# A change to a kernel

A Trainium2 kernel in raw Bass. Each change is traced through the code before it is run; then its result is given, and at the end why.

## The inputs

From the reference program:

~~~python
D_MODEL = 1024
BATCH = 1
SEQ = 1024
DEPTH = 2
CHUNK = 64
Q_BLOCK = 128
RMS_EPS = 1e-6
N_BUCKETS = 32
MAX_DISTANCE = 128
A_HEADS = 4
A_HEAD_DIM = 64
A_V_DIM = 2 * A_HEAD_DIM
A_WIDTH = A_HEADS * A_V_DIM
B_HEADS = 8
B_HEAD_DIM = 64
B_WIDTH = B_HEADS * B_HEAD_DIM
IDX_HEADS = 8
IDX_DIM = 64
TOPK_MAX = 256
BIAS_HEADS = A_HEADS + B_HEADS
L0_WIDTH = A_WIDTH + B_WIDTH
L0_SIZES = (A_HEADS * 2 * A_HEAD_DIM, A_HEADS * 2 * A_HEAD_DIM, A_WIDTH,
            B_WIDTH, B_HEAD_DIM, B_HEAD_DIM,
            IDX_HEADS * IDX_DIM, IDX_DIM, IDX_HEADS,
            L0_WIDTH)
L0_COLS = sum(L0_SIZES)
C_HEADS = 16
C_NOPE = 64
C_ROPE = 32
C_V = 64
Q_LORA = 384
KV_LORA = 256
C_WIDTH = C_HEADS * C_V
ROPE_THETA = 10000.0
L1_SIZES = (Q_LORA, KV_LORA, C_ROPE, C_WIDTH)
L1_COLS = sum(L1_SIZES)
N_EVEN = (DEPTH + 1) // 2
N_ODD = DEPTH // 2
DEPTH_2 = 1
HEAD_DIM = 64
MIX_WIDTH = D_MODEL
ATTN_WIDTH = MIX_WIDTH // 2
FOURIER_WIDTH = MIX_WIDTH - ATTN_WIDTH
Q_PER_KV = 4
def setup_inputs(seed=0):
    out = dict(first_inputs(seed))
    for name, value in second_inputs(seed + 1).items():
        if name != "x":
            out[name + "_2"] = value
    return out
def setup_inputs(seed=0):
    import zlib
    import numpy as np
    out = dict(_drawn_inputs(seed))
    spreads = {}
    factors = {'e_norm': 3.543,
     'e_lam_k1': 5.14,
     'e_lam_q2': 5.408,
     'e_subln': 7.591,
     'o_norm': 8.0,
     'o_q_norm': 8.0,
     'o_kv_norm': 8.0,
     'final_norm': 2.769,
     'rel_bias_2': 4.604,
     'b_ada_2': 3.554,
     'norm_mix_g_2': 8.0,
     'norm_ffn_g_2': 8.0,
     'b_fourier_2': 8.0,
     'q_norm_g_2': 8.0,
     'k_norm_g_2': 8.0,
     'sink_2': 8.0}
    for name, (base, spread) in spreads.items():
        noise = np.random.default_rng([zlib.crc32(name.encode()), seed]).standard_normal(out[name].shape)
        drawn = base * np.exp(spread * noise) if base else spread * noise
        out[name] = __import__('jax').numpy.asarray(drawn.astype(out[name].dtype))
    for name, factor in factors.items():
        out[name] = (out[name] * factor).astype(out[name].dtype)
    return out
~~~

## The kernel

This version passes the check below. Parts that the changes do not touch are left out, as marked.

~~~python
import math
from contextlib import ExitStack
import numpy as np
import concourse.bass as bass
from concourse import mybir
F32 = mybir.dt.float32
F32R = mybir.dt.float32r
I32 = mybir.dt.int32
U32 = mybir.dt.uint32
ALU = mybir.AluOpType
ACT = mybir.ActivationFunctionType
AX = mybir.AxisListType
P = 128
SEQ = 1024
D = 1024
NB = SEQ // P
# ... lines 17 to 25 left out
C_HEADS, C_NOPE, C_ROPE, C_V = 16, 64, 32, 64
C_DIM = C_NOPE + C_ROPE
Q_LORA, KV_LORA = 384, 256
W_HEADS, W_KV, W_DIM = 8, 2, 64
EXPERTS, CAP, FF = 16, 128, 1024
REL_LEN, REL_ZERO = 512, 255
class Core:
    def __init__(self, nc, ctx):
        self.nc, self.ctx = nc, ctx
        self.scope = ctx
        self.taken = []
    def sb(self, name, shape, dtype=F32):
        return self.scope.enter_context(self.nc.sbuf_tensor(name, shape, dtype))
# ... lines 39 to 41 left out
    def lasting_sems(self, name, n):
        return [self.nc.alloc_semaphore(name=f"{name}{i}") for i in range(n)]
# ... lines 44 to 51 left out
class Chain:
    def __init__(self, core, name):
        self.sem, self.n, self.eng = core.sem(name), 0, None
# ... lines 55 to 62 left out
class Tables:
    def __init__(self, k, a, t, onehot, band):
        self.nc, self.a, self.t, self.onehot, self.band = k.nc, a, t, onehot, band
        self.tab1 = k.sb("tab1", [32, 12])
        self.tab2 = k.sb("tab2", [32, 8])
        self.far = k.sb("tab_far", [12, 1])
        self.lamv = k.sb("lamv", [P, 4, A_DIM])
        self.lamp = k.sb("lamp", [P, A_DIM])
        self.lamd = k.sb("lamd", [P, 4])
        self.in_, self.lam_in, self.pe_ = k.sem("tb_in"), k.sem("tb_lam_in"), k.sem("tb_pe")
        self.dot, self.ex, self.ready = k.sem("tb_dot"), k.sem("tb_exp"), k.sem("tb_rows")
        self.link = Chain(k, "tb_chain")
    def load(self, e):
        a, in_ = self.a, self.in_
        e.dma_start(self.t.ident[:], a["c_ident"]).then_inc(in_, 16)
# ... lines 78 to 112 left out
class Norm:
    BUFS = 3
    def __init__(self, k, tag, t, src, gain, hT, ndim=D, keep=None, banks=range(4), xbuf=None, junk=None):
        self.nc, self.t, self.src, self.gain, self.hT, self.ndim = k.nc, t, src, gain, hT, ndim
        self.keep, self.banks = keep, banks
        self.kc = ndim // P
        per = min(4, self.kc)
        self.parts = [(c, min(per, self.kc - c)) for c in range(0, self.kc, per)]
        self.NG = len(self.parts)
        if keep is None:
            self.xbuf = xbuf or [k.sb(f"{tag}_x{i}", [P, ndim]) for i in range(self.BUFS)]
            self.x_in = k.sems(f"{tag}_xin", self.BUFS)
        self.junk = k.sb(f"{tag}_junk", [P, ndim])[:] if junk is None else junk
        self.gcol = k.sb(f"{tag}_g", [P, self.kc])
        self.eps = k.sb(f"{tag}_eps", [P, 1])
        self.warm = k.sb(f"{tag}_warm", [P, 1])
        self.stat = k.sb(f"{tag}_stat", [P, 3, NB])
        self.g_in, self.eps_set = k.sem(f"{tag}_gin"), k.sem(f"{tag}_eps")
        self.squares = k.sem(f"{tag}_sq")
        self.root = k.sem(f"{tag}_root")
        self.scaled = k.sem(f"{tag}_scaled")
        self.turned, self.moved = k.sem(f"{tag}_turned"), k.sem(f"{tag}_moved")
        self.link = Chain(k, f"{tag}_chain")
    def X(self, b):
        return self.keep[:, b, :] if self.keep is not None else self.xbuf[b % self.BUFS][:]
    def load_gains(self, e):
        e.dma_start(self.gcol[:], self.gain).then_inc(self.g_in, 16)
    def load(self, e, b):
        last = b - self.BUFS
        if last >= 0:
            e.wait_ge(self.turned, (last + 1) * self.NG)
        e.dma_start(self.X(b), self.src[b * P:(b + 1) * P, :]).then_inc(self.x_in[b % self.BUFS], 16)
    def act(self, e, b):
# ... lines 146 to 150 left out
        if self.keep is None:
            e.wait_ge(self.x_in[b % self.BUFS], 16 * (b // self.BUFS + 1))
        col = slice(b, b + 1)
        self.nc.scalar.activation(self.junk, self.X(b), ACT.Square, accum_out=self.stat[:, 0, col]).then_inc(self.squares, 1)
# ... lines 155 to 160 left out
    def dve_steps(self, e):
        nc, link, stat = self.nc, self.link, self.stat
# ... lines 163 to 165 left out
        for b in range(NB):
            e.wait_ge(self.root, b + 1)
            link(nc.vector.reciprocal(stat[:, 2, b:b + 1], stat[:, 1, b:b + 1]))
            nc.vector.tensor_scalar(self.X(b), self.X(b), stat[:, 2, b:b + 1], None, ALU.mult).then_inc(self.scaled, 1)
# ... lines 170 to 173 left out
    def move(self, e, b):
        for i, (c, n) in enumerate(self.parts):
            g = b * self.NG + i
            e.wait_ge(self.turned, g + 1)
            self.nc.vector.tensor_tensor(self.hT[:, c:c + n, b * P:(b + 1) * P],
                                         self.t.ps[:, self.banks[g % len(self.banks)], 0:n * P].rearrange("p (c n) -> p c n", n=P),
                                         self.gcol[:, c:c + n].unsqueeze(2).broadcast_to([P, n, P]), ALU.mult).then_inc(self.moved, 1)
    def pe(self, e, b):
        e.wait_ge(self.scaled, b + 1)
        for i, (c, n) in enumerate(self.parts):
# ... lines 184 to 186 left out
            for j in range(n):
                last = self.nc.tensor.transpose(self.t.ps[:, self.banks[g % nb], j * P:(j + 1) * P],
                                                self.X(b)[:, (c + j) * P:(c + j + 1) * P], self.t.ident[:])
# ... lines 190 to 196 stand in the diff
        self.gcol = k.sb(f"{tag}_g", [P, KD])
        self.eps = k.sb(f"{tag}_eps", [P, 1])
        self.warm = k.sb(f"{tag}_warm", [P, 1])
        self.stat = k.sb(f"{tag}_stat", [P, 3, NB])
        self.g_in, self.eps_set, self.sums = k.sem(f"{tag}_gin"), k.sem(f"{tag}_eps"), k.sem(f"{tag}_sums")
        self.root, self.scaled = k.sem(f"{tag}_root"), k.sem(f"{tag}_scaled")
        self.turned, self.moved = k.sem(f"{tag}_turned"), k.sem(f"{tag}_moved")
        self.highs, self.done = k.sem(f"{tag}_highs"), k.sem(f"{tag}_lows")
        self.link = Chain(k, f"{tag}_chain")
    def X(self, b):
        return self.xbuf[b % len(self.xbuf)]
    def load_gains(self, e):
# ... lines 209 to 214 stand in the diff
    def act_roots(self, e):
        e.wait_ge(self.eps_set, 1)
        self.nc.scalar.activation(self.warm[:], self.eps[:], ACT.Sqrt)
        for i in range(2 if self.twice else 1):
            e.wait_ge(self.sums, i + 1)
            self.nc.scalar.activation(self.stat[:, 0, :], self.stat[:, 2, :] if i else self.t.sums[:, 0, 0:NB], ACT.Sqrt,
                                      bias=self.eps[:], scale=1.0 / D).then_inc(self.root, 1)
    def dve_roots(self, e):
        V, link, t, stat = self.nc.vector, self.link, self.t, self.stat
# ... lines 224 to 231 left out
        if not self.twice:
            link(V.reciprocal(stat[:, 1, :], stat[:, 0, :]))
        else:
            link(V.reciprocal(first, stat[:, 0, :]))
            link(V.tensor_tensor(stat[:, 2, :], first, first, ALU.mult))
            V.tensor_tensor(stat[:, 2, :], stat[:, 2, :], second, ALU.mult).then_inc(self.sums, 1)
            e.wait_ge(self.root, 2)
            link(V.reciprocal(stat[:, 1, :], stat[:, 0, :]))
            link(V.tensor_tensor(stat[:, 1, :], stat[:, 1, :], first, ALU.mult))
# ... lines 241 to 253 stand in the diff
        for i in range(self.NG):
            g = b * self.NG + i
            if g >= self.BANKS:
                e.wait_ge(self.moved, g - self.BANKS + 1)
            for j in range(4):
                c = 4 * i + j
                last = self.nc.tensor.transpose(self.t.ps[:, g % self.BANKS, j * P:(j + 1) * P], self.X(b)[:, c * P:(c + 1) * P],
                                                self.t.ident[:])
            last.then_inc(self.turned, 1)
    def dve_move(self, e, b):
        V, t, dst = self.nc.vector, self.t, self.whole[b % 2]
# ... lines 265 to 276 left out
    def act_high(self, e, b):
        e.wait_ge(self.moved, (b + 1) * self.NG)
        self.nc.scalar.activation(self.split[0][:, :, b * P:(b + 1) * P], self.whole[b % 2], ACT.Copy).then_inc(self.highs, 1)
    def dve_low(self, e, b):
        high, low = (x[:, :, b * P:(b + 1) * P] for x in self.split)
        e.wait_ge(self.highs, b + 1)
        self.nc.vector.tensor_tensor(low, self.whole[b % 2], high.bitcast(F32), ALU.subtract).then_inc(self.done, 1)
class RowSums:
    def __init__(self, k, tag, t, junk, x=None, gain=None, gain_in=None):
        self.nc, self.t, self.junk, self.x, self.gain, self.gain_in = k.nc, t, junk, x, gain, gain_in
        self.squared, self.weighted = k.sem(f"{tag}_rows_squared"), k.sem(f"{tag}_rows_weighted")
# ... lines 288 to 310 left out
    def dve(self, e, at, m):
        if self.gain is not None:
            e.wait_ge(self.gain_in, 16)
            e.wait_ge(at.y_done, m + 1)
            self.nc.vector.tensor_tensor(self.x(m), at.y[m % 2][:], self.gain, ALU.mult).then_inc(self.weighted, 1)
    def dve_half(self, e, at, i):
        m, c = NB - 1, slice(512 * i, 512 * i + 512)
        if self.gain is not None:
            e.wait_ge(*at.ended(i))
            self.nc.vector.tensor_tensor(self.x(m)[:, c], at.y[m % 2][:, c], self.gain[:, c], ALU.mult).then_inc(self.weighted, 1)
class Strip:
    def __init__(self, kind, n, loads, put, slot=None, tile=None, of=None):
        self.kind, self.n, self.loads, self.put, self.slot, self.tile, self.of = kind, n, loads, put, slot, tile, of
        self.wide = -(-n // P)
        self.groups = {"T": 2 * self.wide, "K": NB, "X": 2}[kind]
# ... lines 326 to 329 left out
class Projection:
    def __init__(self, k, tag, t, hT, kc, strips, wbuf, banks, norm=None, sequence=None):
        self.k, self.t, self.hT, self.kc, self.strips, self.w, self.banks = k, t, hT, kc, strips, wbuf, banks
        self.norm = norm
        self.w_in = k.sems(f"{tag}_win", len(wbuf))
        self.made = k.sem(f"{tag}_made")
        self.put = k.sem(f"{tag}_put")
        self.sequence = sequence or [(i, j) for i, s in enumerate(strips) for j in range(s.groups)]
        self.turn = {item: g for g, item in enumerate(self.sequence)}
        self.slot = [i % 2 if s.slot is None else s.slot for i, s in enumerate(strips)]
        self.end = [1 + max(self.turn[i, j] for j in range(s.groups)) for i, s in enumerate(strips)]
        self.loaded, self.free, seen, free = [], [], [0] * len(wbuf), [0] * len(wbuf)
        for s, slot, end in zip(strips, self.slot, self.end):
            seen[slot] += 16 * len(s.loads)
            self.loaded.append(seen[slot])
            self.free.append(free[slot])
            free[slot] = end
# ... lines 347 to 352 left out
    def sp(self, e, after=(), before=None):
# ... lines 354 to 365 left out
    def order(self):
# ... lines 367 to 381 left out
    def pe_group(self, e, i, j):
        nc, hT = self.k.nc, self.hT
# ... lines 384 to 419 left out
    def act_group(self, e, i, j):
        s, g = self.strips[i], self.turn[i, j]
        e.wait_ge(self.made, g + 1)
        s.put(e, s.at(j), self.t.ps[:, self.banks[g % len(self.banks)], 0:{"T": 512, "K": s.n, "X": 4 * s.n}[s.kind]]).then_inc(self.put, 1)
class SplitProjection(Projection):
    def __init__(self, k, tag, t, strips, wide, raw, banks, norm, high_at, sequence=None):
        high = [k.sb(f"{tag}_wh{i}", [P, KD, n], F32R) for i, n in enumerate(wide)]
        Projection.__init__(self, k, tag, t, None, KD, strips, high, banks, norm, sequence)
        self.raw, self.high_at = raw, high_at
        self.low = [k.sb(f"{tag}_wl{i}", [P, KD, n], F32R) for i, n in enumerate(wide)]
        self.raw_in, self.highs, self.lows = k.sems(f"{tag}_raw_in", 2), k.sem(f"{tag}_w_highs"), k.sem(f"{tag}_w_lows")
# ... lines 431 to 465 left out
    def dve_low_half(self, e, i, half):
# ... lines 467 to 469 left out
        self.k.nc.vector.tensor_tensor(self.low[slot][:, part, 0:n], self.raw[half][:, :, 0:n],
                                       self.w[slot][:, part, 0:n].bitcast(F32), ALU.subtract).then_inc(self.lows, 1)
# ... lines 472 to 478 stand in the diff
                self.dve_low_half(e, 0, b)
            norm.dve_low(e, b)
# ... lines 481 to 537 left out
class GateTurnedSpill:
    def __init__(self, k, tag, gateT_d, tile=None):
        self.nc = k.nc
        self.tile = tile or [k.sb(f"{tag}_g{i}", [P, 512])[:] for i in range(2)]
        self.ready = k.sem(f"{tag}_gready")
        self.stored = k.lasting_sems(f"{tag}_gst", 2)
        self.gateT_d = gateT_d
# ... lines 545 to 562 left out
class Map:
    def __init__(self, lhsT, rhs, width, adds, sink=None, stage=None):
        self.lhsT, self.rhs, self.width, self.adds, self.sink, self.stage = lhsT, rhs, width, adds, sink, stage
class Pair:
    def __init__(self, block, maps, values, chunk=None, joined=False, out=None, after=None):
        self.block, self.maps, self.values, self.chunk, self.joined = block, maps, values, chunk, joined
        self.out, self.after = out, after
        self.width = maps[0].width
        self.nk = self.width // P
        self.groups = [(c, min(4, self.nk - c)) for c in range(0, self.nk, 4)]
        self.sides = (0,) if joined else (0, 1)
class Turn:
    def __init__(self, n, engine, moved, slot, used):
        self.n, self.bank, self.engine, self.moved, self.slot, self.used = n, 4 + n % 2, engine, moved, slot, used
class PairAttention:
    def __init__(self, k, tag, t, pairs, scale, tiled, lhs_out, w_out, w_in, gate_in, add_end, q_ready=None, mover=None,
# ... lines 579 to 581 left out
        self.q_ready, self.gate, self.aside, self.heads, self.gain, self.gained = q_ready, gate, aside, heads, gain, gained
        self.per, self.sums, self.rows = len(pairs) // NB, sums, rows
        self.order = [pairs[i * self.per].block for i in range(NB)]
        mover = mover or (lambda side: "act")
        sb, sem = k.sb, k.sem
# ... lines 587 to 590 left out
        self.stat = sb(f"{tag}_stat", [P, 6, 8])
        self.y = tiles.get("y") or [sb(f"{tag}_y{i}", [P, D]) for i in range(2)]
        self.scored_by = k.sems(f"{tag}_scored", 2)
# ... lines 594 to 600 left out
        self.y_stored = k.lasting_sems(f"{tag}_y_stored", 2)
        self.end = self.y_half, 2 * (NB - 1)
        self.warm = sb(f"{tag}_warm", [P, 1])
# ... lines 604 to 610 left out
        for u, pair in enumerate(pairs):
# ... lines 612 to 618 left out
            if heads and u % self.per == heads + 2:
                moved["dve"] += 1
                before = [x.used for x in self.turns.values() if x.n == n - 4]
                self.turns[u, "mix"] = Turn(n, "dve", moved["dve"], None, before[0])
                n += 1
            if rows and u >= 2 * self.per and u % self.per == rows.TURN:
                for i in range(2):
                    moved["act"] += 1
                    before = [x.used for x in self.turns.values() if x.n == n - 4]
                    self.turns[u, "row", i] = Turn(n, "act", moved["act"], None, before[0])
                    n += 1
            elif rows and u >= 2 * self.per and u % self.per == rows.TURN + 1:
                moved["act"] += 1
                before = [x.used for x in self.turns.values() if x.n == n - 4]
# ... lines 633 to 651 left out
        n, at = divmod(u, self.per)
# ... lines 653 to 656 left out
    def pe_scores(self, e, *heads):
# ... lines 658 to 667 left out
        for c, side, u in sorted(todo):
# ... lines 669 to 671 left out
            if c1 == pair.width:
                last.then_inc(self.scored_by[side], 1)
# ... lines 674 to 781 left out
    def move(self, e, engine, u, g):
        pair = self.pairs[u]
        n = pair.groups[g][1] * P
        for side in pair.sides:
# ... lines 786 to 791 left out
            dst, src = self.pT[x.slot][:, 0:n], self.t.ps[:, x.bank, 0:n]
            if engine == "act":
                self.k.nc.scalar.activation(dst, src, ACT.Copy).then_inc(self.moved["act"], 1)
            else:
                self.k.nc.vector.tensor_copy(dst, src).then_inc(self.moved["dve"], 1)
    def act_exp(self, e, u, side):
# ... lines 798 to 804 left out
        nc.scalar.activation(self.p[2 * (u % 2) + side][:, 0:pair.width], self.S(u, side)[:, 0:pair.width], ACT.Exp,
                             bias=self.stat[:, 1, s], scale=self.scale,
                             accum_out=self.stat[:, 2, s]).then_inc(self.exped, 1)
    def act_y(self, e, pieces):
        nc, t = self.k.nc, self.t
        for n, h, c in pieces:
# ... lines 811 to 813 left out
            if n >= len(self.y) and h == 0:
                e.wait_ge(self.y_stored[n % 2], 16 * (n // 2))
            nc.scalar.activation(self.y[n % len(self.y)][:, h * 512:(h + 1) * 512], t.ps[:, 7, :], ACT.Copy).then_inc(self.y_half, 1)
    def act(self, e):
        self.k.nc.scalar.activation(self.warm[:], self.t.ident[:, 0:1], ACT.Exp)
        for _, nxt, cur in self.steps():
# ... lines 820 to 830 left out
            if self.sums and cur is not None and cur >= 2 * self.per and cur % self.per in (3, 5):
                if cur % self.per == 5 or self.sums.gain is not None:
                    self.sums.act(e, self, cur // self.per - 2, cur % self.per // 5)
        self.act_y(e, self.pieces(len(self.pairs) - 1))
# ... lines 835 to 840 stand in the diff
            self.rows.act_end(e, self)
    def dve_top(self, e, u, side):
        nc, link, st, pair = self.k.nc, self.link, self.stat, self.pairs[u]
        v = 2 * u + side
        m, s = pair.maps[side], slice(v % 8, v % 8 + 1)
        e.wait_ge(self.scored_by[side], u + 1)
# ... lines 847 to 895 left out
    def dve_out(self, e, u):
# ... lines 897 to 906 left out
        if pair.joined:
            s0 = slice(2 * u % 8, 2 * u % 8 + 1)
            i, part = pair.out
            nc.vector.tensor_scalar(self.mix[i][:, part], self.t.ps[:, 6, 0:P], self.stat[:, 5, s0], None, ALU.mult).then_inc(self.mixed, 1)
# ... lines 911 to 939 left out
    def load_gate(self, e, n, half, gateT_d):
# ... lines 941 to 946 left out
        e.dma_start(self.gate[:, c, :], gateT_d[self.order[n], :, c, :]).then_inc(self.gate_in[half], 16)
# ... lines 948 to 951 left out
    def store(self, e, n, dst):
        b = self.order[n]
        e.wait_ge(self.y_done, n + 1)
        e.dma_start(dst[b * P:(b + 1) * P, :], self.y[n % len(self.y)][:]).then_inc(self.y_stored[n % 2], 16)
# ... lines 956 to 963 left out
    def store_end(self, e, dst):
        b = self.order[NB - 1]
        e.wait_ge(*self.ended(1))
        e.dma_start(dst[b * P:(b + 1) * P, :], self.y[(NB - 1) % len(self.y)][:]).then_inc(self.y_stored[(NB - 1) % 2], 16)
    def stored(self, e):
        for i in range(2):
            e.wait_ge(self.y_stored[i], 16 * (NB // 2))
class RowLogits:
    TURN, COL, CONST = 2, 384, 256
    def __init__(self, k, a, t, gain, y):
        self.nc, self.t, self.a, self.gain, self.y = k.nc, t, a, gain, y
        self.wr, self.wg = k.sb("r_w", [P, KD, EXPERTS]), k.sb("r_wg", [P, KD, 32])
        self.parts = [k.sb(f"r_part{i}", [P, P]) for i in range(2)]
        self.pick = k.sb("r_pick", [P, EXPERTS])
        self.shift = k.sb("r_shift", [P, KD, P])
        self.rT = [k.sb(f"r_rT{i}", [P, KD, P]) for i in range(2)]
        self.junk, self.warm = k.sb("r_junk", [P, D]), k.sb("r_warm", [P, 1])
        self.g_in, self.ready, self.routed, self.squared = (k.sem(f"r_{n}") for n in ("g_in", "ready", "routed", "squared"))
        self.turned, self.act_moved, self.dve_moved = k.sem("r_turned"), k.sem("r_act_moved"), k.sem("r_dve_moved")
        self.link = Chain(k, "r_gain_chain")
# ... lines 984 to 986 left out
    def load(self, e):
        e.dma_start(self.wr[:], rows(self.a["w_router_2"][0])).then_inc(self.g_in, 16)
        e.dma_start(self.gain[:], self.a["norm_ffn_g_2_col"]).then_inc(self.g_in, 16)
    def dve_start(self, e):
# ... lines 991 to 998 left out
        V.tensor_tensor(self.wg[:, :, 0:EXPERTS], self.wr[:], self.gain[:].unsqueeze(2).broadcast_to([P, KD, EXPERTS]), ALU.mult).then_inc(self.ready, 1)
        V.tensor_copy(self.shift[:], t.mod[:, 3 * KD:4 * KD].unsqueeze(2).broadcast_to([P, KD, P])).then_inc(self.ready, 1)
# ... lines 1001 to 1045 left out
        last = at.last_pieces()
# ... lines 1047 to 1086 left out
    def act_end(self, e, at):
# ... lines 1088 to 1097 left out
        self.square(e, NB - 1, slice(512, D), NB)
# ... lines 1099 to 1106 left out
_at = 0
for _b in SEL_BLOCKS:
# ... lines 1109 to 1114 stand in the diff
        t.bias_rows = k.sb("bias_rows", [40, REL_LEN])
        qaT = k.sb("qaT", [P, A_HEADS, SEQ])
# ... lines 1117 to 1123 left out
        with ExitStack() as proj:
            k.scope = proj
            hT = k.sb("l0_hT", [P, KD, SEQ])
            layer0_project(k, a, t, proj, hT, qaT, kaT, va, qbT, kb, vw, sel, bias)
        return layer0_attend(k, a, t, qaT, kaT, va, qbT, kb, vw, sel, bias)
def layer0_project(k, a, t, scope, hT, qaT, kaT, va, qbT, kb, vw, sel, bias):
# ... lines 1130 to 1140 left out
    norm = Norm(k, "n0", t, a["x"][0], a["e_norm_col"], hT,
                xbuf=[bias[:, 4 * i:4 * i + 4, :].rearrange("p h n -> p (h n)") for i in range(3)])
# ... lines 1143 to 1182 left out
    with ExitStack() as s:
# ... lines 1184 to 1268 left out
        def _(e):
# ... lines 1270 to 1283 left out
            def top_k(b, rounds):
                width = (b + 1) * P
                score = sel[:, SEL_AT[b]:SEL_AT[b] + width]
                if rounds[0] == 0:
                    e.wait_ge(used, 8 * (SEL_BLOCKS.index(b) + 1))
# ... lines 1289 to 1305 left out
def layer0_attend(k, a, t, qaT, kaT, va, qbT, kb, vw, sel, bias):
    nc = k.nc
    with ExitStack() as scope:
        k.scope = scope
        wo = k.sb("l0_wo", [P, KD, D])
        xb = [k.sb(f"l0_xb{i}", [P, D]) for i in range(2)]
# ... lines 1312 to 1314 left out
        ms = k.sb("l0_ms", [P, 4, A_HEADS])
        w_in, gain_in = k.sem("l0_wo_in"), k.sem("l0_subln_in")
        x_in = k.sems("l0_x_in", 2)
# ... lines 1318 to 1323 stand in the diff
            part = at.mix[n % 2][:, h * A_V:(h + 1) * A_V]
            if n and h == 0:
# ... lines 1326 to 1334 left out
        def norm_a(e, n):
            V = nc.gpsimd
# ... lines 1337 to 1367 left out
        def add_end(e, n, y):
            e.wait_ge(x_in[n % 2], 16 * (n // 2 + 1))
            return nc.gpsimd.tensor_tensor(y[:], y[:], xb[n % 2][:], ALU.add)
# ... lines 1371 to 1376 stand in the diff
            e.dma_start(subln[:], a["e_subln"][0].unsqueeze(1), allow_slow_non_contiguous=True).then_inc(gain_in, 16)
            for half in range(2):
                at.load_gate(e, 0, half, t.gateT_d)
            e.dma_start(wo[:], rows(a["e_w_o"][0])).then_inc(w_in, 16)
            for n, b in enumerate(order):
                if n >= 2:
                    e.wait_ge(at.y_done, n - 1)
                e.dma_start(xb[n % 2][:], a["x"][0][b * P:(b + 1) * P, :]).then_inc(x_in[n % 2], 16)
                if n + 1 < NB:
                    for half in range(2):
# ... lines 1387 to 1392 stand in the diff
            at.pe(e)
        @block.scalar
# ... lines 1395 to 1397 left out
        def _(e):
            at.dve(e)
            e.wait_ge(x_in[(NB - 1) % 2], 16 * (NB // 2))
            at.dve_end(e, lambda y, c: nc.vector.tensor_tensor(y[:, c], t.ps[:, 7, :], xb[(NB - 1) % 2][:, c], ALU.add).then_inc(at.y_half, 1))
        @block.gpsimd
        def _(e):
            e.wait_ge(gain_in, 16)
            nc.gpsimd.tensor_scalar(subln[:], subln[:], 1.0 - LAM_INIT, None, ALU.mult).then_inc(gained, 1)
            for n in range(NB):
# ... lines 1407 to 1412 stand in the diff
    KQ, KK = Q_LORA // P, KV_LORA // P
    with ExitStack() as persist:
# ... lines 1415 to 1428 left out
        order = [NB - 1, *range(NB - 1)]
        q_in, q_stored = k.sems("l1_q_in", 2), k.sems("l1_qst", 2)
        layer1_heads(k, a, t, lat, qlT, klT, kT, v, wkv, wkv_in, order, rooms[3], q_in, q_stored)
        return layer1_attend(k, a, t, kT, v, order, gate, q_in, q_stored, *rooms)
def layer1_project(k, a, t, scope, lat, qlT, klT, raw, wkv, wkv_in, before):
    nc = k.nc
    k.scope = scope
# ... lines 1436 to 1444 stand in the diff
    nkv = Norm(k, "nkv", t, None, a["o_kv_norm_col"], klT, KV_LORA, lat[:, :, Q_LORA:Q_LORA + KV_LORA], junk=flat[1][:, 512:512 + KV_LORA])
    NK, NV, G0, G1 = range(4)
    pr = SplitProjection(k, "l1", t, [
        Strip("K", nl // 2, [(0, W[:, 0:nl // 2])], put_K(nc, lat, 0, nl // 2)),
        Strip("K", nl // 2, [(0, W[:, nl // 2:nl])], put_K(nc, lat, nl // 2, nl)),
# ... lines 1450 to 1455 stand in the diff
        def _(e):
            pr.sp(e, before)
# ... lines 1458 to 1503 left out
def layer1_heads(k, a, t, lat, qlT, klT, kT, v, wkv, wkv_in, order, q_room, q_in, stored):
# ... lines 1505 to 1507 left out
    with ExitStack() as scope:
        k.scope = scope
        qT = [k.sb(f"l1_qT{i}", [C_DIM, C_HEADS, P]) for i in range(2)]
# ... lines 1511 to 1524 left out
        def _(e):
# ... lines 1526 to 1528 left out
            for n, b in enumerate(order):
                e.wait_ge(qmoved, 4 * (n + 1))
                e.dma_start(t.qT_d[b], qT[n % 2][:].rearrange("p h n -> p (h n)")).then_inc(stored[n % 2], 16)
                if n == 1:
                    e.wait_ge(made, NK + NV)
                    e.wait_ge(stored[0], 16)
                    e.dma_start(q_room[0:C_DIM, :], t.qT_d[order[0]]).then_inc(q_in[0], 16)
# ... lines 1536 to 1635 left out
class Modulation:
    PARTS = 16
    BANK, COL = 6, 256
    def __init__(self, k, a, t):
        self.nc, self.t, self.W, self.bias = k.nc, t, a["w_ada_2"][0], a["b_ada_2_col"]
        self.n = 6 * D // self.PARTS
        self.steps = self.PARTS * KD // 2
        self.w = [k.sb(f"ada_w{i}", [P, 2, self.n]) for i in range(2)]
        self.acc = [k.sb(f"ada_acc{i}", [P, self.n]) for i in range(2)]
        self.c = k.sb("ada_c", [P, KD])
        self.b_col = k.sb("ada_bcol", [P, 6 * KD])
        self.ones = k.sb("ada_ones", [P, 1])
        self.c_dram = a["c_2_col"]
        self.c_in, self.silu, self.w_in = k.sem("ada_c_in"), k.sem("ada_silu"), k.sems("ada_in", 2)
        self.done, self.ops = k.sem("ada_done"), 0
        self.b_in, self.one = k.sem("ada_b_in"), k.sem("ada_one")
        self.whole, self.summed = k.sem("ada_whole"), k.sem("ada_summed")
# ... lines 1653 to 1666 left out
    def step(self, e, i):
# ... lines 1668 to 1684 left out
        if i % 4 == 3:
            pool.nop().then_inc(self.whole, 1)
    def pe(self, e, part):
        nc, n = self.nc, self.n // P
        e.wait_ge(self.one, 1)
        e.wait_ge(self.whole, part + 1)
# ... lines 1691 to 1699 left out
def layer1_attend(k, a, t, kT, v, order, gate, q_in, q_stored, room, room1, room2, room3, room4):
    nc = k.nc
    with ExitStack() as scope:
        k.scope = scope
        wo = k.sb("l1_wo", [P, KD, D])
        xb, gain = (room1[:, i * D:(i + 1) * D] for i in range(2))
# ... lines 1706 to 1708 left out
        qT = [x[0:C_DIM, :].rearrange("p (h n) -> p h n", n=P) for x in (room3, room4)]
        w_in, g_in = k.sem("l1_wo_in"), k.sems("l1_g_in", 2)
        ada = Modulation(k, a, t)
        x_in, gain_in = k.sems("l1_x_in", 2), k.sem("l1_gain_in")
# ... lines 1713 to 1729 left out
        def add_end(e, n, y):
            if n == 0:
                e.wait_ge(w_in, 16)
            e.wait_ge(x_in[0], 16 * (n + 1))
            return nc.gpsimd.tensor_tensor(y[:], y[:], x(n), ALU.add)
        sums = RowSums(k, "l1", t, [t.ps[:, 2 * i:2 * i + 2, :].rearrange("p b n -> p (b n)") for i in range(2)], x, gain, gain_in)
        at = PairAttention(k, "a1", t, pairs, C_DIM ** -0.5, False, lambda n, b, c: at.mixT[n % 2][:, c, :], wo,
                           (w_in, 16), g_in, add_end, q_ready, gate=gT, aside=sum_ada, sums=sums, tiles=dict(
                               p=[room[:, i * SEQ:(i + 1) * SEQ] for i in range(4)],
# ... lines 1739 to 1744 stand in the diff
            def load_q(n):
                e.wait_ge(q_stored[n % 2], 16 * (n // 2 + 1))
                if n >= 2:
                    e.wait_ge(at.scored_by[1], at.per * (n - 1))
                e.dma_start((room3, room4)[n % 2][0:C_DIM, :], t.qT_d[order[n]]).then_inc(q_in[n % 2], 16)
            def load_x(n):
                if n == NB - 1:
                    e.wait_ge(at.mixed, NB * at.per)
                elif n:
                    e.wait_ge(sums.squared, 2 * n)
                    e.wait_ge(at.y_stored[(n - 1) % 2], 16 * ((n - 1) // 2 + 1))
                e.dma_start(x(n), t.x1_d[order[n] * P:(order[n] + 1) * P, :]).then_inc(x_in[n // (NB - 1)], 16)
            def store(n):
                e.wait_ge(sums.weighted, n + 1 if n < NB - 1 else NB + 1)
                e.dma_start(t.x2_d[order[n] * P:(order[n] + 1) * P, :], x(n)).then_inc(at.y_stored[n % 2], 16)
# ... lines 1760 to 1767 left out
            e.dma_start(gain, a["final_norm"].unsqueeze(0).broadcast_to([P, D])).then_inc(gain_in, 16)
            for n in range(NB):
# ... lines 1770 to 1772 left out
                    store(n - 2)
                    load_x(n - 1)
# ... lines 1775 to 1780 stand in the diff
        @block.tensor
        def _(e):
# ... lines 1783 to 1788 left out
        def _(e):
            at.dve(e)
            ada.dve(e)
            e.wait_ge(x_in[1], 16)
            at.dve_end(e, lambda y, c: nc.vector.tensor_tensor(y[:, c], t.ps[:, 7, :], x(NB - 1)[:, c], ALU.add).then_inc(at.y_half, 1))
        @block.gpsimd
        def _(e):
            ada.start(e)
            first = [ada.steps * sum(b + 5 for b in order[:n]) // sum(b + 5 for b in order) for n in range(NB + 1)]
            for n in range(NB):
                for i in range(first[n], first[n + 1]):
# ... lines 1800 to 1805 stand in the diff
    def __init__(self, k, t):
        self.nc, self.t = k.nc, t
        self.m_row = k.sb("mod_rows", [self.NM, P])
        self.turned, self.moved, self.out = (k.sem(f"mod_{n}") for n in ("turned", "moved", "out"))
    def pe(self):
        self.nc.tensor.transpose(self.t.ps[0:self.NM, 7, 0:P], self.t.mod[:], self.t.ident[:]).then_inc(self.turned, 1)
# ... lines 1812 to 1819 left out
def mixing(k, a, t, ufT, qtok, gain, before):
    with ExitStack() as persist:
        k.scope = persist
        v = k.sb("m_v", [P, NB, W_KV * W_DIM])
        qT = k.sb("m_qT", [P, 4, SEQ])
        kk = k.sb("m_kk", [P, W_KV, SEQ])
# ... lines 1826 to 1839 left out
        def load_window(e):
# ... lines 1841 to 1843 left out
            e.dma_start(g1[:], t.mod_d[2 * D:3 * D].unsqueeze(0).broadcast_to([P, D])).then_inc(w_in, 16)
        keep = [x[:].rearrange("p c n -> p (c n)")[:, i * D:(i + 1) * D] for x in (ufT, qtok) for i in range(4)]
        router = RowLogits(k, a, t, gain, keep)
        fourier_stage(k, a, t, ufT, yfT, bd, bcol, load_window, router)
        return keep, window_attend(k, a, t, yfT, qT, kk, v, keep, bias, wo, g1, sink, w_in, b_in, router)
def mixing_project(k, a, t, scope, before, ufT, qtok, v, qT, kk, raw, bd, small, bcol):
    nc, ps = k.nc, t.ps
    ktok = k.sb("m_k", [P, NB, W_KV * W_DIM])
# ... lines 1852 to 1858 stand in the diff
        j = at[0]
        nc.scalar.activation(qtok[:, j, 3 * P:], ps[:, 0:P], ACT.Copy)
# ... lines 1861 to 1901 left out
    def _(e):
        def turn(b):
# ... lines 1904 to 1909 left out
            nc.tensor.transpose(ps[:, at + 1, 0:P], ktok[:, b, :], t.ident[:]).then_inc(turned, 1)
# ... lines 1911 to 1930 left out
    def _(e):
# ... lines 1932 to 1942 left out
        for item in pr.order():
            pr.act_item(e, item)
            n = by_pair.index(item) if item in by_pair else -1
            if n == 1:
                e.wait_ge(mean, 1)
                nc.scalar.activation(ms[:, 2, :, :], ms[:, 1, :, :], ACT.Sqrt).then_inc(root, 1)
# ... lines 1949 to 2066 left out
def window_attend(k, a, t, yfT, qT, kk, v, keep, bias, wo, g1, sink, w_in, b_in, router):
    nc = k.nc
    with ExitStack() as scope:
        k.scope = scope
        xb = [k.sb(f"w_xb{i}", [P, D]) for i in range(2)]
        x_in = k.sems("w_x_in", 2)
        scaled, normed = k.sem("w_scaled"), k.sem("w_normed")
# ... lines 2074 to 2093 left out
        at = PairAttention(k, "a2", t, pairs, W_DIM ** -0.5, True,
                           lambda n, b, c: yfT[:, c, b * P:(b + 1) * P] if c < 4 else at.mixT[n % 2][:, c - 4, :], wo,
                           (w_in, 32), None, add_end, mover=lambda side: "dve" if side else "act", tiles={"y": keep}, rows=router,
                           aside=lambda e, u: router.pe_beside(e, at, u))
        added = k.sem("w_added")
        at.end = added, 0
# ... lines 2100 to 2146 left out
        weights = ExpertWeights(k, a)
# ... lines 2148 to 2156 left out
class ExpertWeights:
    SLOTS, RAWS = 3, 4
    HK = KD // 2
    GATE, UP, DOWN = range(3)
    def __init__(self, k, a):
        self.nc = k.nc
        self.mats = [a["w_gate_2"][0], a["w_up_2"][0], a["w_down_2"][0]]
        self.N = 6 * EXPERTS
        self.raw = [k.sb(f"x_raw{i}", [P, self.HK, FF])[:] for i in range(self.SLOTS)]
        self.k = k
        self.w = [[k.sb(f"x_w{i}{part}", [P, self.HK, FF], F32R) for part in "hl"] for i in range(self.SLOTS)]
        self.w_in = k.sems("x_w_in", self.RAWS)
        self.high_made = k.sem("x_w_high")
        self.split = k.sem("x_w_split")
        self.used = k.sem("x_w_used")
# ... lines 2172 to 2177 left out
    def load(self, e, n, m, x):
        half = slice((n % 2) * self.HK * P, (n % 2 + 1) * self.HK * P)
        src = self.mats[m][x, half, :] if isinstance(x, int) else self.mats[m][bass.ds(x, 1), half, :].rearrange("a b c -> (a b) c")
# ... lines 2181 to 2186 left out
    def high(self, e, n):
        if n < self.N:
            i = n % self.SLOTS
            e.wait_ge(self.w_in[n % self.RAWS], 16 * (n // self.RAWS + 1))
            if n >= self.SLOTS:
                e.wait_ge(self.used, n - self.SLOTS + 1)
            self.nc.scalar.activation(self.w[i][0][:].rearrange("p k n -> p (k n)"),
                                      self.raw[n % self.RAWS].rearrange("p k n -> p (k n)"), ACT.Copy).then_inc(self.high_made, 1)
    def low(self, e, n, engine=None):
        if n < self.N:
            i = n % self.SLOTS
            e.wait_ge(self.high_made, n + 1)
            high, rest = (x[:].rearrange("p k n -> p (k n)") for x in self.w[i])
            (engine or self.nc.vector).tensor_tensor(rest, self.raw[n % self.RAWS].rearrange("p k n -> p (k n)"), high.bitcast(F32),
                                                     ALU.subtract).then_inc(self.split, 1)
def router_stage(k, a, t, keep, at, gate_w, token, weights, gather):
    nc, ps = k.nc, t.ps
    E, HALF = EXPERTS, NB // 2
    with ExitStack() as scope:
        k.scope = scope
        eps, warm = k.sb("r_eps", [P, 1]), k.sb("c_warm", [P, 1])
        stat = k.sb("r_stat", [P, 2, NB])
# ... lines 2209 to 2217 left out
        x_out, summed, root, scaled = k.sem("r_x_out"), k.sem("r_summed"), k.sem("r_root"), k.sem("r_scaled")
# ... lines 2219 to 2222 left out
        per = lambda ap: ap.unsqueeze(2).broadcast_to([P, NB, E])
# ... lines 2224 to 2301 left out
def expert_stage(k, a, t, gate_w, token, gain, weights, room, gather, gathered):
# ... lines 2303 to 2308 left out
    with ExitStack() as scope:
# ... lines 2310 to 2313 left out
        hT = [k.sb(f"x_hT{part}", [P, KD, P], F32R) for part in "hl"]
# ... lines 2315 to 2326 left out
        def _(e):
            e.dma_start(g2[:], t.mod_d[5 * D:6 * D].unsqueeze(0).broadcast_to([P, D])).then_inc(small, 16)
# ... lines 2329 to 2362 left out
        def _(e):
# ... lines 2364 to 2381 left out
            def chunk(x, lhs, m, bank, i, c):
                n = weights.at(x, m) + i
                high, low = w[n % SLOTS]
# ... lines 2385 to 2423 left out
            def last_down():
                n = weights.at(LAST, DOWN)
                e.wait_ge(silu, LAST + 1)
                for half in range(2):
                    cols = slice(half * 512, (half + 1) * 512)
                    for i in range(2):
                        e.wait_ge(w_split, n + i + 1)
                        e.wait_ge(hsplit, 2 * LAST + i + 1)
                        high, low = w[(n + i) % SLOTS]
# ... lines 2433 to 2447 left out
        def _(e):
# ... lines 2449 to 2466 left out
            for c in range(HK):
                e.wait_ge(xturn, 1)
                last = nc.scalar.activation(xf[:, c, :], ps[:, 4, c * P:(c + 1) * P], ACT.Identity, scale=gain[:, c:c + 1],
                                            bias=t.mod[:, 3 * KD + c:3 * KD + c + 1])
# ... lines 2471 to 2475 left out
            weights.high(e, 3)
            weights.high(e, 4)
            first_of_h(0)
            def high_h(x, dst):
                for i in range(2):
# ... lines 2481 to 2489 stand in the diff
                high_h(x, hT)
                weights.high(e, 6 * x + 7)
                weights.high(e, 6 * x + 8)
                first_of_h(x + 1)
                weights.high(e, 6 * x + 9)
                rows_x(x + 2)
                weights.high(e, 6 * x + 10)
            high_h(LAST, last_hT)
            weights.high(e, weights.N - 1)
        @block.vector
        def _(e):
# ... lines 2501 to 2527 left out
            def result(x):
# ... lines 2529 to 2531 left out
                else:
                    e.wait_ge(small, 16)
# ... lines 2534 to 2542 stand in the diff
                weights.low(e, 6 * x + 7)
                weights.low(e, 6 * x + 8)
                if x < LAST - 1:
                    weights.low(e, 6 * x + 9)
                    result(x)
                    low_x(x + 2)
                    weights.low(e, 6 * x + 10)
            result_h(LAST)
            weights.low(e, weights.N - 3)
            weights.low(e, weights.N - 2)
# ... lines 2553 to 2568 left out
    t.ident = k.sb("ident", [P, P])
# ... lines 2570 to 2573 left out
    t.x1_d = k.dram("x1_d", [SEQ, D])
    t.x2_d = k.dram("x2_d", [SEQ, D])
    t.xn_d = k.dram("xn_d", [SEQ, D])
    t.mod_d = k.dram("mod_d", [6 * D])
    t.mod = k.sb("mod", [P, 6 * KD])
# ... lines 2579 to 2594 left out
    norm = 1 / math.sqrt(64 * SEQ)
# ... lines 2596 to 2602 left out
def build_program(nc, a, out):
    with ExitStack() as ctx:
# ... lines 2605 to 2607 left out
        at = layer0(k, a, t)
        k.clear_semaphores()
        at = layer1(k, a, t, at)
# ... lines 2611 to 2614 left out
        gain = k.sb("e_gain", [P, KD])
        keep, at = mixing(k, a, t, ufT, qtok, gain, at)
# ... lines 2617 to 2637 left out
~~~

## The check

Each version is built for the chip and then run in the instruction-level simulator with its race detector on. The run must end, and the outputs must be finite and agree with the reference within bounds. A version can fail by a data race, a semaphore race, a deadlock, NaN or inf, wrong values, a read of memory that it has not written, or a refusal by the build. The simulator fills memory that was never written with NaN and refuses most reads of bytes that still belong to an earlier tile.

## Change 1, to the kernel above

~~~diff
--- before.py
+++ after.py
@@ -190,7 +190,8 @@
             last.then_inc(self.turned, 1)
 class SummedNorm:
     BANKS, NG = 4, 2
-    def __init__(self, k, tag, t, src, gain, split, whole, xbuf, last, mod=None, twice=False):
+    def __init__(self, k, tag, t, src, gain, split, whole, xbuf, last, early, mod=None, twice=False):
+        self.early = early
         self.nc, self.t, self.src, self.gain, self.split, self.whole = k.nc, t, src, gain, split, whole
         self.xbuf, self.last, self.mod, self.twice = xbuf, last, mod, twice
         self.x_in = k.sems(f"{tag}_xin", len(xbuf))
@@ -209,6 +210,8 @@
         e.dma_start(self.gcol[:], self.gain).then_inc(self.g_in, 16)
     def load(self, e, b):
         n = len(self.xbuf)
+        if b == 0:
+            return
         if b >= n:
             e.wait_ge(self.turned, (b - n + 1) * self.NG)
         e.dma_start(self.X(b), self.src[b * P:(b + 1) * P, :]).then_inc(self.x_in[b % n], 16)
@@ -241,13 +244,12 @@
         e.wait_ge(self.g_in, 16)
         if self.mod is not None:
             link(V.scalar_tensor_tensor(self.gcol[:], self.mod[0], 1.0, self.gcol[:], ALU.add, ALU.mult))
-    def dve_scale(self, e, b):
-        n = len(self.xbuf)
-        e.wait_ge(self.x_in[b % n], 16 * (b // n + 1))
-        self.nc.vector.tensor_scalar(self.X(b), self.X(b), self.stat[:, 1, b:b + 1], None, ALU.mult).then_inc(self.scaled, 1)
+    def dve_scale_first(self, e):
+        e.wait_ge(self.early, 16)
+        self.nc.vector.tensor_scalar(self.X(0), self.X(0), self.stat[:, 1, 0:1], None, ALU.mult).then_inc(self.scaled, 1)
     def act_scale(self, e, b):
         n = len(self.xbuf)
-        e.wait_ge(self.x_in[b % n], 16 * (b // n + 1))
+        e.wait_ge(self.x_in[b % n], 16 * (b // n + (b % n > 0)))
         self.nc.scalar.activation(self.X(b), self.X(b), ACT.Copy, scale=self.stat[:, 1, b:b + 1]).then_inc(self.scaled, 1)
     def pe(self, e, b):
         e.wait_ge(self.scaled, b + 1)
@@ -472,7 +474,7 @@
     def dve_rows(self, e):
         norm = self.norm
         norm.dve_roots(e)
-        norm.dve_scale(e, 0)
+        norm.dve_scale_first(e)
         for b in range(NB):
             norm.dve_move(e, b)
             if b < 2:
@@ -835,6 +837,7 @@
         if self.sums:
             for i in range(1 if self.sums.gain is None else 2):
                 self.sums.act(e, self, NB - 2, i)
+            self.k.nc.scalar.activation(self.warm[:], self.t.ident[:, 0:1], ACT.Sqrt)
             for half in range(2):
                 self.sums.act_half(e, self, half)
         if self.rows:
@@ -1109,6 +1112,7 @@
     SEL_AT[_b] = _at
     _at += (_b + 1) * P
 SEL_LEN = _at
+EARLY0, EARLY1 = 1664, 776
 def layer0(k, a, t):
     with ExitStack() as persist:
         k.scope = persist
@@ -1318,6 +1322,7 @@
         g_in = k.sems("l0_g_in", 2)
         squared, done, gained, ops = k.sem("l0_squared"), k.sem("l0_pool_done"), k.sem("l0_gained"), 0
         order = [0, NB - 1, *range(1, NB - 1)]
+        early = k.lasting_sems("l0_early", 1)[0]
         def near(h, b):
             return (0, bias[:, h, P:2 * P]) if b == 0 else ((b - 1) * P, bias[:, h, :])
         def squares(e, n, h):
@@ -1371,6 +1376,8 @@
         at = PairAttention(k, "a0", t, pairs, A_DIM ** -0.5, True, lambda n, b, c: at.mixT[n % 2][:, c, :], wo,
                            (w_in, 16), g_in, add_end, gate=gT, heads=A_HEADS, gain=subln, gained=gained,
                            sums=RowSums(k, "l0", t, [k.sb("l0_junk", [P, D])[:]]))
+        k.sb("l0_room", [P, EARLY0])
+        early_rows = k.sb("l0_early_rows", [P, D])
         block = scope.enter_context(nc.Block())
         @block.sync
         def _(e):
@@ -1387,6 +1394,8 @@
                         at.load_gate(e, n + 1, half, t.gateT_d)
                 if n:
                     at.store(e, n - 1, t.x1_d)
+            e.wait_ge(at.y_stored[0], 16)
+            e.dma_start(early_rows[:], t.x1_d[order[0] * P:(order[0] + 1) * P, :]).then_inc(early, 16)
             at.store_end(e, t.x1_d)
         @block.tensor
         def _(e):
@@ -1407,6 +1416,7 @@
                 norm_a(e, n)
                 if n:
                     at.pool(e, n - 1)
+        at.early = early
         return at
 def layer1(k, a, t, before):
     nc = k.nc
@@ -1436,9 +1446,9 @@
     hT = [k.sb(f"l1_hT{part}", [P, KD, SEQ], F32R) for part in "hl"]
     W = a["o_w_in"][0]
     nl = Q_LORA + KV_LORA + C_ROPE
-    xbuf = [k.sb(f"n1_x{i}", [P, D])[:] for i in range(3)]
+    xbuf = [k.sb(f"n1_x{i}", [P, D])[:] for i in (1, 2)]
     whole = [k.sb(f"n1_whole{i}", [P, KD, P])[:] for i in range(2)]
-    norm = SummedNorm(k, "n1", t, t.x1_d, a["o_norm_col"], hT, whole, xbuf, before.order[NB - 1])
+    norm = SummedNorm(k, "n1", t, t.x1_d, a["o_norm_col"], hT, whole, [None, *xbuf], before.order[NB - 1], before.early)
     flat = [x.rearrange("p c n -> p (c n)") for x in norm.whole]
     gate = GateTurnedSpill(k, "l1", t.gateT_d, [flat[0][:, 0:512], flat[0][:, 512:1024]])
     nq = Norm(k, "nq", t, None, a["o_q_norm_col"], qlT, Q_LORA, lat[:, :, 0:Q_LORA], junk=flat[1][:, 0:Q_LORA])
@@ -1450,6 +1460,7 @@
         Strip("T", 512, [(0, W[:, nl:nl + 512])], gate.put(0)),
         Strip("T", 512, [(0, W[:, nl + 512:nl + 1024])], gate.put(1)),
     ], (512, 512), raw, range(4, 8), norm, {(4,): 1, (1, 3): G0, (G0, 1): G1})
+    norm.xbuf[0] = k.sb("n1_x0", [P, D])[:]
     with ExitStack() as s:
         block = s.enter_context(nc.Block())
         @block.sync
@@ -1739,6 +1750,7 @@
                                over=[room[:, 5 * SEQ + i * P:5 * SEQ + (i + 1) * P] for i in range(2)],
                                y=[room1[:, 2 * D:3 * D], room2[:, 0:D]],
                                mixT=[room2[:, D:2 * D].rearrange("p (c n) -> p c n", n=P), k.sb("a1_mixT1", [P, KD, P])]))
+        early = k.lasting_sems("l1_early", 1)[0]
         block = scope.enter_context(nc.Block())
         @block.sync
         def _(e):
@@ -1775,6 +1787,9 @@
                 if n + 1 < NB:
                     for half in range(2):
                         at.load_gate(e, n + 1, half, t.gateT_d)
+            e.wait_ge(at.scored_by[1], at.per * (NB - 1))
+            e.wait_ge(at.y_stored[order.index(0) % 2], 16 * (order.index(0) // 2 + 1))
+            e.dma_start(room3[:, EARLY1:EARLY1 + D], t.x2_d[0:P, :]).then_inc(early, 16)
             load_x(NB - 1)
             store(NB - 2)
             store(NB - 1)
@@ -1800,6 +1815,7 @@
                     ada.step(e, i)
                 if n:
                     at.pool(e, n - 1)
+        at.early = early
         return at
 class ModulationRows:
     NM = 6 * KD
@@ -1852,7 +1868,7 @@
     hT = [k.sb(f"m_hT{part}", [P, KD, SEQ], F32R) for part in "hl"]
     norm = SummedNorm(k, "nm", t, t.x2_d, a["norm_mix_g_2_col"], hT,
                       [ufT[:, i, :].rearrange("p (c n) -> p c n", n=P) for i in (1, 2)],
-                      [*(qT[:, i, :] for i in range(4)), *(kk[:, i, :] for i in range(2))], before.order[NB - 1],
+                      [*(qT[:, i, :] for i in (2, 0, 1, 3)), *(kk[:, i, :] for i in range(2))], before.order[NB - 1], before.early,
                       (t.mod[:, KD:2 * KD], t.mod[:, 0:KD]), twice=True)
     W = a["w_in_2"][0]
     def put_qkv(e, at, ps):
@@ -2481,9 +2497,9 @@
                     e.wait_ge(hturn, 2 * x + i + 1)
                     nc.scalar.activation(flat(dst[0][:, 4 * i:4 * i + 4, :]), ps[:, 2 + i, :], ACT.Copy).then_inc(hhigh, 1)
             for x in range(LAST):
+                weights.high(e, 6 * x + 5)
                 if x == 0:
                     rows_x(1)
-                weights.high(e, 6 * x + 5)
                 weights.high(e, 6 * x + 6)
                 if x:
                     e.wait_ge(w_used, done(x - 1, DOWN))
@@ -2534,9 +2550,9 @@
                 nc.vector.scalar_tensor_tensor(yo[:], ps[:, 6:8, :].rearrange("p a n -> p (a n)"), gate_w[:, x:x + 1], g2[:],
                                                ALU.mult, ALU.mult).then_inc(yready, 1)
             for x in range(LAST):
+                weights.low(e, 6 * x + 5)
                 if x == 0:
                     low_x(1)
-                weights.low(e, 6 * x + 5)
                 result_h(x)
                 weights.low(e, 6 * x + 6)
                 low_h(x, hT)
~~~

### Trace

1. The diff in order.
 - `SummedNorm`: new argument `early`; `load` returns for b = 0; `dve_scale_first` waits `early`; `act_scale` gets a new count on `x_in`.
 - `dve_rows`: calls `dve_scale_first`.
 - `PairAttention.act`: adds a `Sqrt` into `self.warm` before `act_half`.
 - Constants EARLY0 = 1664 and EARLY1 = 776.
 - `layer0_attend`: lasting semaphore `l0_early`, pad `l0_room` [128,1664], `l0_early_rows` [128,1024], and a late SP load from `x1_d`.
 - `layer1_project`: `n1_x0` is allocated after the projection, and slot 0 starts as `None`.
 - `layer1_attend`: semaphore `l1_early`, and an SP load of `x2_d[0:P]` into `room3[:, 776:1800]`.
 - `mixing_project`: xbuf order becomes qT 2, 0, 1, 3, then kk 0, 1.
 - `expert_stage`: `high(5)` goes before `rows_x(1)` on ACT, and `low(5)` before `low_x(1)` on DVE.

2. Counts on `x_in`. Could a wait ask for one load too many, or too few?
 - Layer 1, n = 3. Slot 0 is loaded at b = 3 and 6. `act_scale(3)` waits 16*(1+0) = 16 and `act_scale(6)` waits 32. Slot 1 has b = 1, 4, 7, with waits 16, 32, 48. Slot 2 has b = 2, 5, with 16, 32.
 - Mixing, n = 6. b = 1..5 wait 16, b = 6 on slot 0 waits 16, and b = 7 on slot 1 waits 32.
 - Reload of slot 0: `load(3)` waits `turned` >= 2, both groups of block 0. Those transposes follow `scaled` >= 1, hence `dve_scale_first`, hence `early`. The reload therefore cannot overtake the early rows. Every count agrees.

3. Layer 0's early load. Is `x1_d` block 0 written when it is read? `order[0]` = 0, and `store(0)` adds 16 to `y_stored[0]`. Stores 2, 4 and 6 add to the same semaphore, so could a mixture make 16? `act_y` for n = 2 waits `y_stored[n % 2]` >= 16*(2//2) = 16 before overwriting that y, and `store(2)` follows `y_done` >= 3. Store 0 is therefore complete before store 2 is issued. The Trainium skill's page on DMA says that only the full 16 means all data landed, and that sharing a semaphore between DMAs in flight is the danger; here they are not in flight together. The load sits after the loop, where stores 0..6 are already issued, and `store_end` follows it. Nothing that completes store 0 waits for the early load, so there is no cycle.

4. The handover into layer 1. `k.clear_semaphores()` runs between layers while the DMA may still be in flight. `early` comes from `lasting_sems`, as does `y_stored`, outside `k.sem`. It has one increment of 16 and one wait of 16, on DVE before X(0) is read. Who writes `n1_x0`? Only the DMA under the name `l0_early_rows`, so the two must share an address. The preceding allocations lie in left-out lines (1117 to 1123, 1312 to 1314, 1415 to 1428), so this sum cannot be formed. The pad of 1664 floats and moving `n1_x0` to the end are what would place it; the printed lines show no contradiction. The added 1664*4 + 4096 = 10752 bytes per partition in layer 0 cannot be totalled either.

5. `None` in `norm.xbuf[0]`: the constructor takes only `len(xbuf)` and stores the list. `norm.xbuf[0] = k.sb(...)` runs before the Block in which `X(0)` is called. The scope is still `scope`. This closes.

6. Layer 1's early load into `room3`. Could PE still read it as qT? `order` is [7,0,...,6]; n = 6 uses room3 and n = 7 room4. The wait is `scored_by[1]` >= per*7, covering pairs of n = 0..6. PE scores side 0 of a pair before its side 1, and the tensor engine page states that matmuls complete in program order, so side 0 is done too. `load_q` uses the same formula, per*(n-1), with n standing at 8. Columns 776..1799 fit the 2048 that the "(h n)" view gives. `room3` partitions 96..127 have no printed reader.

7. Source rows: `order.index(0)` = 1, so the wait is `y_stored[1]` >= 16. `load_x(2)` already waited `y_stored[1]` >= 16 before x could be reused, and `store(3)` comes later, so the 16 belongs to store 1. Deadlock? The next line, `load_x(7)`, waits `mixed` >= NB*per, which comes later than the scores of n = 6. The new waits hold back nothing that those scores need, since every q and gate load was issued in the loop or before it.

8. Where does `room3` + 776 fall in mixing? The printed uses give room at least 5*1024+256 = 5376 floats, room1 3072 and room2 2048, a sum of 10496; plus 776 is 11272. In mixing, two views of four D-wide slices (`ufT`, `qtok`) give 8192, `e_gain` 8, `m_v` 1024, and two qT slices 2048, a sum of 11272. The sums agree to the float if both runs begin at the same base, with rooms in index order. The left-out lines fix that base, but exact agreement is strong evidence. The new slot order makes slot 0 that very slice, qT[:,2,:].

9. Slot permutation in mixing: b = 6 now lands in qT[:,2] and b = 7 in qT[:,0]. `load` still guards each by `turned`. Later writes of qT as heads are in left-out lines; the set of slices is unchanged, but which block lies where is not, so this rests on those writes following the last transposes. No printed line contradicts it.

10. The `Sqrt` warm-up: input `ident` holds 0 and 1, so it is finite. `self.warm` was last written by the opening `Exp` on ACT, and no line reads the value. `act_half` follows with its own waits, and the table load is placed by the compiler. No counter moves.

11. Expert reorder at x = 0. `high(5)` waits `w_in[1]` >= 32 and `used` >= 3. Item 2 is the first half of UP for expert 0. Does PE need `rows_x(1)` to finish item 2? That move supplies expert 1's activations, whose first weight is item 4. PE's body is left out, but the printed banks separate: row transposes go through bank 4, h through 2 and 3, y through 6 and 7. `low(5)` waits `high_made` >= 6, supplied by ACT without `low_x(1)`. `high_made` and `split` keep their order in n. No cycle shows.

12. Weighing. No certain fault appears. The riskiest accesses are the two reads under new names; waits order both, the mixing address agrees at 11272, and the layer 0 address rests on unprinted sizes. The access most in need of closing, the overwrite of `room3`, is closed by `e.wait_ge(at.scored_by[1], at.per * (NB - 1))`. The forecast is that the version passes, with the remaining risk in the layer 0 placement.

Verdict before the run: it passes the check (chance of passing: 80 in 100).

### Result

The version read memory that it had not written, or went out of bounds.

~~~text
RuntimeError: Attempt to read data for sbuf tensor n1_x0 (id: 97) accessed memory that's potentially conflicting with
  - l0_early_rows (line 38, 
~~~

## Trying a fix

The message, cut after "(line 38,", says that a read of `n1_x0` met bytes of `l0_early_rows`. In `layer0_attend` the SP load writes `early_rows` from `x1_d`. In layer 1, `norm.xbuf[0] = k.sb("n1_x0", [P, D])[:]` makes a new tensor, and `load` returns for b = 0, so nothing writes its first rows. `dve_scale_first` then reads them under that name. `early` orders the data but leaves the bytes with the earlier tensor; equal addresses do not help. That assignment set the message off. `mixing_project` has the same slip: the load into `room3[:, 776:1800]` is read as `qT[:, 2, :]`. A repair must read each early row under the name that was written. Passing the views on keeps the loads and the space; one tensor over all layers would cost room. The exact overlay in layer 1 is likely only.

~~~diff
--- before.py
+++ after.py
@@ -1418,4 +1418,5 @@
                     at.pool(e, n - 1)
         at.early = early
+        at.early_rows = early_rows[:]
         return at
 def layer1(k, a, t, before):
@@ -1461,5 +1462,6 @@
         Strip("T", 512, [(0, W[:, nl + 512:nl + 1024])], gate.put(1)),
     ], (512, 512), raw, range(4, 8), norm, {(4,): 1, (1, 3): G0, (G0, 1): G1})
-    norm.xbuf[0] = k.sb("n1_x0", [P, D])[:]
+    k.sb("n1_x0", [P, D])
+    norm.xbuf[0] = before.early_rows
     with ExitStack() as s:
         block = s.enter_context(nc.Block())
@@ -1817,4 +1819,5 @@
                     at.pool(e, n - 1)
         at.early = early
+        at.early_rows = room3[:, EARLY1:EARLY1 + D]
         return at
 class ModulationRows:
@@ -1869,5 +1872,5 @@
     norm = SummedNorm(k, "nm", t, t.x2_d, a["norm_mix_g_2_col"], hT,
                       [ufT[:, i, :].rearrange("p (c n) -> p c n", n=P) for i in (1, 2)],
-                      [*(qT[:, i, :] for i in (2, 0, 1, 3)), *(kk[:, i, :] for i in range(2))], before.order[NB - 1], before.early,
+                      [before.early_rows, *(qT[:, i, :] for i in (0, 1, 3)), *(kk[:, i, :] for i in range(2))], before.order[NB - 1], before.early,
                       (t.mod[:, KD:2 * KD], t.mod[:, 0:KD]), twice=True)
     W = a["w_in_2"][0]
~~~

Every access of slot 0 now goes by the tensor that the early load wrote, in layer 1 and in mixing, while `n1_x0` and `qT[:, 2, :]` still reserve the place. Counts, waits and allocation totals stay. The risk is an overlay that is not exact: then a neighbour's bytes would be overwritten or read. Mixing agrees at 11272 floats; layer 1 rests on left-out sizes. Use of a view after its scope has closed is a smaller risk. A pass is likelier than not. Chance of passing: 73 in 100.

The patched version passed the check.

The pass bears out the cause in layer 1. The `room3` hunk was not tested alone, and the failing run stopped before that site. If the old and new places coincide, which rests on left-out lines, the program does the same work on the same bytes and the patch only quiets the ownership check; the patched version was not run on a chip. No load, wait or overlap is given up.

## Why change 1 failed

The rule that decides the case stands in the check's own text: the simulator "refuses most reads of bytes that still belong to an earlier tile". A semaphore orders a write and a read, but does not hand bytes to another tensor. Before the change, `load` filled block 0 through `self.X(b)`, the same view that the scaling then read.

If the two addresses coincide, as the overlap suggests, a chip would read the same bytes with or without the patch (not run there). Exact equality is likely, not printed.

The trace in hindsight. Step 4 went wrong. It asked who writes `n1_x0`, answered "Only the DMA under the name `l0_early_rows`, so the two must share an address", and then treated a shared address as sufficient. The check judges the owner of the bytes as well. The printed lines were enough to expect a refusal: either the bytes overlap and belong to another tensor, or they were never written.

Step 8 left out the same question. Its sum of 11272 floats recounts correctly, but matching addresses for `room3` and `qT[:,2,:]` do not make one name's data readable under the other. The patched version carries the writer's view at both sites.

Step 5 checked only that `None` was replaced in time, not who fills the replacement. Step 12 called the two renamed reads the riskiest accesses, yet left only the layer 0 address open; that waits order both does not answer ownership. Its sentence "No certain fault appears" is therefore false, and so is step 4's "the printed lines show no contradiction". The counts in steps 2, 3, 6 and 7 hold.

To carry over. When a change loads data in one stage and reads it in a later one through a newly allocated tensor at the same address, check under which tensor the bytes were last written. A semaphore and an equal address do not satisfy a checker that tracks ownership.
